# A change to a kernel

A Trainium2 kernel in Tile for eight cores. Each change is traced through the code before it is run; then its result is given, and at the end why.

## The inputs

From the reference program:

~~~python
D_MODEL = 1024
BATCH = 1
SEQ = 256
DEPTH = 2
CTX_LEN = 256
GRID_W = 64
GLA_HEADS = 4
GLA_DK = 64
GLA_DV = 128
GLA_KW = GLA_HEADS * GLA_DK
GLA_VW = GLA_HEADS * GLA_DV
DECAY_RANK = 16
GATE_NORMALIZER = 16.0
CHUNK = 64
CONV_CH = D_MODEL - GLA_VW
CONV_K = 3
MIX_W = GLA_VW + CONV_CH
PROJ_SIZES = (GLA_KW, GLA_KW, GLA_VW, GLA_VW, DECAY_RANK, DECAY_RANK, CONV_CH, CONV_CH, CONV_CH)
PROJ_W = sum(PROJ_SIZES)
D_FF = 2816
N_EXPERTS = 8
TOP_K = 2
D_FF_EXPERT = 3584
N_DENSE = (DEPTH + 1) // 2
N_MOE = DEPTH // 2
EPS = 1e-6
kernel_name = "hybrid_gla_shortconv_moe_dit"
_drawn_inputs = setup_float32
def setup_float32(seed: int = 0) -> dict:
    key = jax.random.key(0)
    ks = iter(jax.random.split(key, 32))
    nrm = lambda shape, scale: jax.random.normal(next(ks), shape, jnp.float32) * scale
    gain = lambda shape: 1.0 + nrm(shape, 0.02)
    d = D_MODEL
    return {
        "x": nrm((BATCH, SEQ, d), 1.0),
        "c": nrm((BATCH, d), 1.0),
        "ctx": nrm((BATCH, CTX_LEN, d), 1.0),
        "c_ctx": nrm((d,), 1.0),
        "w_mod": nrm((DEPTH, d, 6 * d), d ** -0.5),
        "b_mod": nrm((DEPTH, 6 * d), 0.02),
        "g_mix_pre": gain((DEPTH, d)),
        "g_mix_post": gain((DEPTH, d)),
        "w_in": nrm((DEPTH, d, PROJ_W), d ** -0.5),
        "w_decay": nrm((DEPTH, 2, DECAY_RANK, GLA_KW), DECAY_RANK ** -0.5),
        "b_decay": nrm((DEPTH, 2, GLA_KW), 0.5),
        "gla_norm": gain((DEPTH, GLA_DV)),
        "conv_w": nrm((DEPTH, CONV_K, CONV_CH), CONV_K ** -0.5),
        "w_out": nrm((DEPTH, MIX_W, d), MIX_W ** -0.5),
        "g_ffn_pre": gain((DEPTH, d)),
        "g_ffn_post": gain((DEPTH, d)),
        "w1": nrm((N_DENSE, d, D_FF), d ** -0.5),
        "w3": nrm((N_DENSE, d, D_FF), d ** -0.5),
        "w2": nrm((N_DENSE, D_FF, d), D_FF ** -0.5),
        "w_router": nrm((N_MOE, d, N_EXPERTS), d ** -0.5),
        "e_w1": nrm((N_MOE, N_EXPERTS, d, D_FF_EXPERT), d ** -0.5),
        "e_w3": nrm((N_MOE, N_EXPERTS, d, D_FF_EXPERT), d ** -0.5),
        "e_w2": nrm((N_MOE, N_EXPERTS, D_FF_EXPERT, d), D_FF_EXPERT ** -0.5),
    }
def setup_float32(seed=0):
    import zlib
    import numpy as np
    out = dict(_drawn_inputs(seed))
    spreads = {}
    factors = {'gla_norm': 4.047}
    for name, (base, spread) in spreads.items():
        noise = np.random.default_rng([zlib.crc32(name.encode()), seed]).standard_normal(out[name].shape)
        drawn = base * np.exp(spread * noise) if base else spread * noise
        out[name] = __import__('jax').numpy.asarray(drawn.astype(out[name].dtype))
    for name, factor in factors.items():
        out[name] = (out[name] * factor).astype(out[name].dtype)
    return out
def setup_inputs():
    return {k: jnp.asarray(v).astype(jnp.bfloat16) for k, v in setup_float32(0).items()}
~~~

## The kernel

This version passes the check below. Parts that the changes do not touch are left out, as marked.

~~~python
from contextlib import ExitStack
import ml_dtypes
import numpy as np
import concourse.bass as bass
from concourse import mybir
from concourse.kernels.custom_comms.mesh import (
    tile_mesh_allgather_device,
    tile_mesh_alltoall_device,
)
FP32 = mybir.dt.float32
BF = mybir.dt.bfloat16
I32 = mybir.dt.int32
# ... lines 13 to 16 left out
G8 = [list(range(8))]
SET6 = "natural_log_exp_and_others"
EPS = 1e-6
RB = 57344
# ... lines 21 to 32 left out
def _consts():
# ... lines 34 to 37 left out
    mask1 = np.ones((128, 2, 256))
# ... lines 39 to 47 left out
    cmb64 = (p[:, None] % 64 == p[None, :] % 64).astype(float)
    cmb32 = (p[:, None] % 32 == p[None, :] % 32).astype(float)
    iota = np.ascontiguousarray(np.broadcast_to(np.arange(256)[None, :], (128, 256)))
    f = (p < 64).astype(float)
    b = 1.0 - f
# ... lines 53 to 59 stand in the diff
        for q in range(16):
            k, sg_ = q // 2, q % 2
            if sg_ == (j % 64) // 32 and k // 4 == j // 64:
# ... lines 63 to 69 stand in the diff
    out = outs[0]
    ctx = ExitStack()
    with ctx:
# ... lines 73 to 84 left out
        P1 = ctx.enter_context(tc.sbuf_pool(name="persist", bufs=1))
        AR = ctx.enter_context(tc.sbuf_pool(name="arena", bufs=1))
        T1 = ctx.enter_context(ExitStack())
        T = T1.enter_context(tc.sbuf_pool(name="temps", bufs=1))
        PX = ctx.enter_context(ExitStack())
        PS = PX.enter_context(tc.psum_pool(name="ps", bufs=8))
        def ps(shape, dt=FP32, name="ps"):
            return PS.tile(shape, dt, name=name, tag="ps")
        def ar(shape, dt, off, name):
            return AR.tile(shape, dt, offset=off, name=name)
        def dep(inst, on, cls):
            tc.add_manual_dep(
                inst.ins, on.ins.name, mybir.DependencyInfo(cls, mybir.DependencyReason.DATA), reason="order"
            )
        Sync, NoSync = mybir.DependencyClass.Sync, mybir.DependencyClass.NoSync
        chain = []
        gates = []
# ... lines 102 to 111 left out
        xt = ar([128, 4, 1024], BF, RB + 12288, "xt")
        crow = P1.tile([28, 128], BF, name="crow")
        rows = T.tile([128, 128], BF, name="rows")
# ... lines 115 to 122 stand in the diff
        wmod0 = ar([128, 8, 768], BF, RB, "wmod0")
# ... lines 124 to 173 left out
        for nh in range(2):
# ... lines 175 to 185 left out
        wr = T.tile([128, 8, 8], BF, name="wr")
# ... lines 187 to 191 left out
        wout0 = load_wout(0, RB + 35328)
        fw13 = ar([128, 2, 8, 352], BF, RB + 55296, "fw13")
        wmod1 = ar([128, 8, 768], BF, 43008, "wmod1")
# ... lines 195 to 200 left out
        def load_layer0():
            load_fw13(1)
            for k in range(4):
                load(
# ... lines 205 to 210 stand in the diff
        load_fw13(0)
# ... lines 212 to 224 left out
        identb = cb[:, 0:128]
        onesb = cb[:, 128:256]
        ustrict = cb[:, 256:384]
        mask1 = cm[:, 0:512]
        mask2 = cm[:, 512:640].rearrange("p (g i) -> p g i", g=4)
# ... lines 230 to 235 stand in the diff
        cT = P1.tile([128, 28], FP32, name="cT")
# ... lines 237 to 246 left out
        sc = P1.tile([128, 4, 8], BF, name="sc")
        nc.vector.tensor_copy(sc[:, 0:2].rearrange("p s k -> p (s k)"), t_e[:])
# ... lines 249 to 268 stand in the diff
            return mods[:].rearrange("p r (j s) -> p (r j) s", s=2).rearrange("p (g k) s -> p g k s", g=6)
        def rstd(out_ap, ss, n):
            nc.scalar.activation(out_ap, ss, AF.Ln, scale=1.0 / n, bias=eps1)
            return nc.scalar.activation(out_ap, out_ap, AF.Exp, scale=-0.5)
# ... lines 273 to 275 left out
        def stats(s):
# ... lines 277 to 279 left out
            nc.vector.scalar_tensor_tensor(
                junk2[:], xt[:, 2 * s + 1, :], 1.0, xt[:, 2 * s + 1, :], ALU.mult, ALU.mult,
                accum_out=ss4[:, 2 * s + 1 : 2 * s + 2],
# ... lines 283 to 301 left out
        def evac_x(s, k):
# ... lines 303 to 305 left out
            else:
                nc.vector.tensor_scalar(
                    hT0[:, k, s, :], src, sc1[:, k, s : s + 1], sh1[:, k, s : s + 1], ALU.mult, ALU.add
                )
        stats(0)
# ... lines 311 to 317 stand in the diff
        nc.vector.tensor_copy(rowT[:], rt_ps[:])
# ... lines 319 to 333 left out
        def mixer(l, win, hS_w, hM_w, hM_r, early, window):
# ... lines 335 to 340 stand in the diff
                        nc.tensor.matmul(p[:, t, :], lhsT=hw(k, t), rhs=win[:, k, 0:width], start=(i == 0), stop=(i == 7))
            def proj(c0):
                p = ps([128, 256])
# ... lines 344 to 352 stand in the diff
                aT = T.tile([32, 256], BF, name=f"aT{s}")
# ... lines 354 to 360 stand in the diff
                if after is not None:
                    dep(i, after, NoSync)
                nc.scalar.activation(zt[:], zt[:], AF.Exp, scale=-1.0)
                return zt, nc.scalar.activation(zt[:], zt[:], AF.Ln, bias=1.0)
            def decay_sum(la, zt, s, after=None):
                i = nc.vector.tensor_tensor(la[:], la[:], zt[:], ALU.subtract)
                if after is not None:
                    dep(i, after, NoSync)
# ... lines 369 to 393 stand in the diff
            for i, w in enumerate((128, 64, 32)):
# ... lines 395 to 402 left out
            PB = PM.rearrange("p (b w) -> p b w", w=32)
# ... lines 404 to 415 stand in the diff
                n = e1 - e0
# ... lines 417 to 424 left out
            nc.scalar.activation(E[:, 2, :], D[:, 1, :], AF.Exp, scale=1.0 / 16)
            nc.scalar.activation(E[:, 3:5, :], D[:, 2:4, :], AF.Exp, scale=1.0 / 16)
# ... lines 427 to 436 stand in the diff
            vM = T.tile([128, 2, 128], BF, name="vM")
            nc.scalar.copy(vM[:], M_ps[:, :, 0:128])
            vS = T.tile([128, 2, 128], BF, name="vS")
            nc.scalar.copy(vS[:], S_ps[:, :, 0:128])
# ... lines 441 to 463 left out
                    blk(X1[r + w : r + 2 * w, jt, b0 : b0 + w], kb, li, 2 + li, b0 + w, b0 + 2 * w, b0, b0 + w)
# ... lines 465 to 472 stand in the diff
            Et_ps = ps([128, 2, 128], BF)
            for t in range(2):
                nc.tensor.transpose(Et_ps[:, t, :], EkS[:, 128 * t : 128 * t + 128], identb)
# ... lines 476 to 485 left out
            st = T.tile([128, 128], BF, name="st")
# ... lines 487 to 544 left out
        def row_source(srcs, after=None):
            n = len(srcs)
            tp = ps([16, 4, 128])
            for i, v in enumerate(srcs):
                nc.tensor.transpose(tp[:, i, :], v.rearrange("p k s -> p (k s)"), identf)
            rw = T.tile([16, 2, 4, 128], BF, name="rowsrc", tag="rowsrc")
            nc.scalar.copy(rw[:, 0, 0:n], tp[:, 0:n])
            i = nc.vector.tensor_tensor(rw[:, 1, 0:n], tp[:, 0:n], rw[:, 0, 0:n], ALU.subtract)
# ... lines 553 to 564 stand in the diff
                        )
                        dep(mm, pe, NoSync)
# ... lines 567 to 572 stand in the diff
            if plus1:
                nc.vector.scalar_tensor_tensor(t[:], mods[:, g], 1.0, gb, ALU.add, ALU.mult)
            else:
# ... lines 576 to 603 stand in the diff
            hw = width // halves
            for i in range(halves):
                sl_ = slice(hw * i, hw * i + hw)
                nc.vector.scalar_tensor_tensor(XS[:, sl_], t2[:, sl_], rr[:, 0:1], XS[:, sl_], ALU.mult, ALU.add)
# ... lines 608 to 629 stand in the diff
                        cc.remote_dma_broadcast_einops(
                            flat[q], owns[q][:].rearrange("p n b t -> p (n b t)"), remote_sem=cc.sems[q], repeat="R p f -> S p R f"
# ... lines 632 to 637 stand in the diff
            return b // 2, 2 * n + b % 2
        def silu_table(after):
            dep(nc.scalar.preload_act_table_set("silu_and_others"), after, NoSync)
        GG1 = T.tile([128, 512], FP32, name="GG1")
        SC2 = T.tile([128, 512], FP32, name="SC2")
        SH2 = T.tile([128, 512], FP32, name="SH2")
        GG2 = ar([128, 512], FP32, RB + 8192, "GG2")
        SC1b = ar([128, 512], FP32, RB + 10240, "SC1b")
        SH1b = ar([128, 512], FP32, RB + 51712, "SH1b")
# ... lines 647 to 655 stand in the diff
            win0,
            lambda k, t: hT0[:, k, 0, 128 * t : 128 * t + 128],
            lambda k, t: hT0[:, k, bass.ds(m_pe, 1), 128 * t : 128 * t + 128].rearrange("p a t -> p (a t)"),
            lambda k: hT0[:, k, bass.ds(m_pe, 1), :].rearrange("p a t -> p (a t)"),
# ... lines 660 to 692 stand in the diff
            for f, fw in enumerate(FW):
                for w in range(2):
                    for i, k in enumerate(ks):
                        mm = nc.tensor.matmul(
# ... lines 697 to 702 left out
                        if half == 1:
                            first = first or mm
                if half == 1:
                    sl = T.tile([128, 512], FP32, name="sl", tag="w2", bufs=3)
                    last_silu = nc.scalar.activation(sl[:fw], fps[f, 0][:fw], AF.Silu)
                    nc.vector.tensor_tensor(ffu[:fw, f, :], fps[f, 1][:fw], sl[:fw], ALU.mult)
        mods1 = gather_mods(1, modown1)
        rw = row_source(
# ... lines 711 to 716 stand in the diff
        precv = ar([128, 8, 512], BF, RB + 28672, "precv")
        for s in range(8):
            p = ps([128, 512])
            for f, fw in enumerate((128, 128, 96)):
                for nh in range(2):
                    pe = nc.tensor.matmul(
# ... lines 723 to 727 left out
                        tile_position=(0, 64 * nh),
                    )
            if s % 2:
                act = nc.scalar.copy(psend[:, s, :], p[:])
            else:
# ... lines 733 to 749 stand in the diff
            nc.scalar.dma_start(
                out=xres[32 * dq : 32 * dq + 32, :], in_=res[64 * nh + 32 : 64 * nh + 64, 256 * half : 256 * half + 256]
# ... lines 752 to 754 left out
        for dst, lo in ((hM1, bass.ds(m_dve * 32, 32)), (hS1, slice(0, 32))):
# ... lines 756 to 764 left out
        wout1 = load_wout(1, RB + 57344)
        load_w2(0, 28672)
        load_w13(1, 0, 43008)
        GG1x, SC2x, SH2x = (T.tile([128, 512], FP32, name=n_)[:, 0:256] for n_ in ("GG1", "SC2", "SH2"))
        GG2x = P1.tile([128, 256], FP32, name="GG2x")
        rw = row_source(
            [
                combT(mods1, 4, gT(2, 1), True, "ct2")[:], combT(mods1, 2, gT(1, 1), False, "ct1")[:], mods1[:, 3],
# ... lines 773 to 782 stand in the diff
            return pre_
        Y, abt = [], []
        pre, mr1 = mixer(
# ... lines 786 to 790 left out
# ... lines 791 to 813 stand in the diff
        tpv = tp[:].rearrange("p b (n t) -> p b n t", n=4)
        HG = ar([128, 8, 8, 32], BF, RB, "HG")
        own = P1.tile([128, 4, 2, 32], BF, name="hown32")
        nc.vector.tensor_copy(own[:].rearrange("p n b t -> p b n t"), tpv)
        ownlo = P1.tile([128, 4, 2, 32], BF, name="hownlo")
# ... lines 819 to 832 stand in the diff
            cc.remote_dma_broadcast_einops(
                HGf, own[:].rearrange("p n b t -> p (n b t)"), remote_sem=cc.sems[0], repeat="R p f -> S p R f"
            )
# ... lines 836 to 842 stand in the diff
        T = ctx.enter_context(tc.sbuf_pool(name="moe", bufs=1, reuse_waits="tile"))
# ... lines 844 to 876 left out
        sel = T.tile([128, 2, 4], FP32, name="sel")
# ... lines 878 to 892 left out
        nc.vector.tensor_scalar(cnti[:, 1:3, :], cnt[:, 1:3, :], 1.0, None, ALU.add)
# ... lines 894 to 904 stand in the diff
        exi = nc.scalar.activation(dd[:], dd[:], AF.Exp)
        pre = nc.scalar.preload_act_table_set("silu_and_others")
        dep(pre, exi, NoSync)
# ... lines 908 to 912 left out
        wsel = T.tile([128, 2, 4], FP32, name="wsel")
# ... lines 914 to 917 left out
        _, ns = nc.values_load_multi_w_load_instructions(
# ... lines 919 to 924 left out
        sr1, sr2, sr3 = srs[0:4], srs[4:8], srs[8:12]
        hgs = {}
# ... lines 927 to 933 stand in the diff
                    nc.tensor.matmul(
                        gp[:, k2_, :].shape_from_register(sr1[e]),
# ... lines 936 to 940 left out
# ... lines 941 to 962 stand in the diff
            u = us.pop((e, f))
            for c in range(2):
                for nh in range(2):
# ... lines 966 to 971 left out
            if f == 6:
                for i in range(4):
                    if i % 2:
                        nc.scalar.copy(Yb[e][:, i, :], Y[i][:])
# ... lines 976 to 988 stand in the diff
                            ab[:, w, :].shape_from_register(sr1[e]),
                            lhsT=w13e[e, w][:, k, 128 * f : 128 * f + 128],
                            rhs=hgs[e][:, k, :].shape_from_register(sr1[e]),
# ... lines 992 to 1006 left out
# ... lines 1007 to 1037 stand in the diff
        s1 = T.tile([128, 1], FP32, name="s1")
        nc.scalar.activation(jk[:], y, AF.Square, accum_out=s1[:])
# ... lines 1040 to 1052 stand in the diff
~~~

## The check

Each version is built for the chip and then run in the instruction-level simulator with its race detector on. The run must end, and the outputs must be finite and agree with the reference within bounds. A version can fail by a data race, a semaphore race, a deadlock, NaN or inf, wrong values, a read of memory that it has not written, or a refusal by the build. The simulator fills memory that was never written with NaN and refuses most reads of bytes that still belong to an earlier tile. Tile gives a tile its slot at its first write; tiles of one tag take their slots in the order in which the code first writes them, while other ready work may be reordered; a deadlock over slots is found when the kernel is built.

## Change 1, to the kernel above

~~~diff
--- before.py
+++ after.py
@@ -53,7 +53,8 @@
     sg = (f - b) / 16.0
     cols = np.stack([f / 16, b / 16, -b, sg, -sg, EPS + 0 * f, 64 * EPS + 0 * f, -1 + 0 * f], axis=1)
     cf = np.concatenate([ident, cols], axis=1)
-    cg = np.concatenate([cmb64, cmb32], axis=1)
+    cmb16 = ((p[:, None] % 16 == p[None, :] % 16) & (p[:, None] // 64 == p[None, :] // 64)).astype(float)
+    cg = np.concatenate([cmb64, cmb32, cmb16], axis=1)
     sel64 = np.zeros((128, 4, 128))
     sel32 = np.zeros((128, 2, 128))
     for j in range(128):
@@ -63,7 +64,12 @@
                 sel64[q, k % 4, j] = 1.0
             if sg_ == 1 and k // 2 == j // 32:
                 sel32[q, k % 2, j] = 1.0
-    cs = np.concatenate([sel64.reshape(128, 512), sel32.reshape(128, 256)], axis=1)[0:16]
+    sel16 = np.zeros((128, 2, 128))
+    for j in range(128):
+        for k in range(8):
+            if k // 2 == (j // 16) % 4:
+                sel16[2 * k + 1, k % 2, j] = 1.0
+    cs = np.concatenate([sel64.reshape(128, 512), sel32.reshape(128, 256), sel16.reshape(128, 256)], axis=1)[0:16]
     return [v.astype(ml_dtypes.bfloat16) for v in (cb, cm, iota, cs)] + [v.astype(np.float32) for v in (cf, cg)]
 def kernel(tc, ins, outs):
     nc = tc.nc
@@ -115,8 +121,8 @@
         cb = P1.tile([128, 384], BF, name="cb")
         cm = T.tile([128, 640], BF, name="cm")
         cf = P1.tile([128, 136], FP32, name="cf")
-        cg = P1.tile([128, 256], FP32, name="cg")
-        csel = ar([16, 768], BF, RB + 53760, "csel")
+        cg = P1.tile([128, 384], FP32, name="cg")
+        csel = ar([16, 1024], BF, 55296, "csel")
         iotab = P1.tile([128, 256], BF, name="iotab")
         io4 = P1.tile([128, 4], FP32, name="io4")
         fl = T.tile([128, 2], FP32, name="fl")
@@ -205,6 +211,7 @@
                     wmod1[:, 2 * k : 2 * k + 2, :],
                     ins["w_mod"][1, 256 * k : 256 * k + 256].rearrange("(k p) c -> p k c", p=128),
                 )
+        def load_fw2():
             load(fw2[:, 0:2, :], ins["w2"][0, 0:256, :].rearrange("(k p) c -> p k c", p=128))
             load(fw2[0:96, 2, :], ins["w2"][0, 256:352, :])
             load(wr[:], ins["w_router"][0].rearrange("(k p) e -> p k e", p=128))
@@ -230,6 +237,7 @@
         identf = cf[:, 0:128]
         cmb64 = cg[:, 0:128]
         cmb32 = cg[:, 128:256]
+        cmb16 = cg[:, 256:384]
         maskf16, maskb16, nmaskb, sg, nsg, eps1, epsc, mone = (cf[:, 128 + i : 129 + i] for i in range(8))
         ct_ps = ps([128, 28], BF)
         nc.tensor.transpose(ct_ps[:], crow[:], identb[0:28, 0:28])
@@ -249,20 +257,26 @@
         nc.vector.tensor_tensor(
             sc[:, 2:4].rearrange("p s k -> p (s k)"), t_e[:], sc[:, 0:2].rearrange("p s k -> p (s k)"), ALU.subtract
         )
-        def compute_mods(l, wmod):
+        def compute_mods(l, wmod, after=None):
             mp = ps([128, 6, 4])
             for j in range(6):
                 for k in range(8):
-                    nc.tensor.matmul(
+                    mm = nc.tensor.matmul(
                         mp[:, j, :], lhsT=wmod[:, k, 128 * j : 128 * j + 128], rhs=sc[:, :, k], start=(k == 0), stop=(k == 7)
                     )
+                    if after is not None:
+                        dep(mm, after, NoSync)
+            return mp
+        def own_mods(l, mp, after=None):
             own = P1.tile([128, 12], FP32, name=f"modown{l}")
             ov_ = own[:].rearrange("p (j s) -> p j s", s=2)
-            nc.vector.tensor_tensor(
+            i = nc.vector.tensor_tensor(
                 ov_, mp[:, :, 0:2], cT[:, 16 + 6 * l : 22 + 6 * l].unsqueeze(2).to_broadcast([128, 6, 2]), ALU.add
             )
+            if after is not None:
+                dep(i, after, NoSync)
             nc.vector.tensor_tensor(ov_, ov_, mp[:, :, 2:4], ALU.add)
-            return own, mp
+            return own
         def gather_mods(l, own):
             mods = P1.tile([128, 8, 12], FP32, name=f"mods{l}")
             tile_mesh_allgather_device(tc, mods[:], own[:], "R p f -> S p R f", replica_groups=G8)
@@ -311,7 +325,7 @@
         for k in range(8):
             transpose_x(0, k)
         stats(1)
-        mods0 = gather_mods(0, compute_mods(0, wmod0)[0])
+        mods0 = gather_mods(0, own_mods(0, compute_mods(0, wmod0)))
         rt_ps = ps([128, 128], BF)
         nc.tensor.transpose(rt_ps[:], rows[:], identb)
         rowT = P1.tile([128, 128], FP32, name="rowT")
@@ -335,6 +349,8 @@
             bd = rowT[:, 84 + l : 85 + l]
             M_ps = ps([128, 2, 160])
             S_ps = ps([128, 2, 224])
+            if l == 1:
+                warm(10, rcm, M_ps[:].rearrange("p a b -> p (a b)"))
             def proj_tok(p, hw, width):
                 for t in range(2):
                     for i, k in enumerate(KORD):
@@ -344,9 +360,11 @@
                 for i, k in enumerate(KORD):
                     nc.tensor.matmul(p[:], lhsT=win[:, k, c0 : c0 + 128], rhs=hM_r(k), start=(i == 0), stop=(i == 7))
                 return p
-            def decay_z(p, s):
+            def decay_z(p, s, after=None):
                 a_ = T.tile([128, 2, 32], BF, name=f"a{s}")
-                nc.vector.tensor_copy(a_[:], p[:, :, 128:160])
+                i = nc.vector.tensor_copy(a_[:], p[:, :, 128:160])
+                if after is not None:
+                    dep(i, after, NoSync)
                 aT_ps = ps([32, 2, 128], BF)
                 for t in range(2):
                     nc.tensor.transpose(aT_ps[:, t, :], a_[:, t, :], identb)
@@ -354,7 +372,7 @@
                 nc.vector.tensor_copy(aT[:], aT_ps[:].rearrange("p a b -> p (a b)"))
                 z_ps = ps([128, 256])
                 nc.tensor.matmul(z_ps[:], lhsT=wdec[:, l, :], rhs=aT[:], start=True, stop=True)
-                return z_ps
+                return z_ps, i
             def decay_ln(z_ps, s, after=None):
                 zt = T.tile([128, 256], FP32, name=f"zt{s}", tag=f"zt{s}")
                 i = nc.scalar.activation(zt[:], z_ps[:], AF.Abs, bias=bd)
@@ -369,25 +387,24 @@
                 C = T.tile([128, 256], FP32, name=f"C{s}", tag=f"C{s}")
                 nc.vector.tensor_tensor_scan(C[:], onesb[:, 0:1].to_broadcast([128, 256]), la[:], 0.0, ALU.mult, ALU.add)
                 bias2 = T.tile([128, 1], FP32, name=f"bias{s}")
-                nc.vector.scalar_tensor_tensor(la[:], la[:], nmaskb, C[:], ALU.mult, ALU.add)
+                i = nc.vector.scalar_tensor_tensor(la[:], la[:], nmaskb, C[:], ALU.mult, ALU.add)
                 nc.vector.tensor_tensor(bias2[:], C[:, 255:256], maskb16 if s == "M" else maskf16, ALU.mult)
-                return la, bias2
+                return la, bias2, i
+            if l == 0:
+                proj_tok(S_ps, hS_w, 224)
             proj_tok(M_ps, hM_w, 160)
-            zM = decay_z(M_ps, "M")
-            proj_tok(S_ps, hS_w, 224)
-            zS = decay_z(S_ps, "S")
+            zM, _ = decay_z(M_ps, "M")
             srcs = early()
-            zS = decay_z(S_ps, "S")
             ztM, lnM = decay_ln(zM, "M")
             laM = T.tile([128, 256], FP32, name="laM")
             nc.vector.tensor_scalar(laM[:], zM[:], bd, 0.0, ALU.add, ALU.min)
-            PMt, biasM = decay_sum(laM, ztM, "M")
+            PMt, biasM, pmi = decay_sum(laM, ztM, "M")
             PM = PMt[:]
-            laS = T.tile([128, 256], FP32, name="laS")
-            nc.vector.tensor_scalar(laS[:], zS[:], bd, 0.0, ALU.add, ALU.min)
             q_ps = proj(288)
+            if l == 1:
+                proj_tok(S_ps, hS_w, 224)
             k_ps = proj(160)
-            ztS, _ = decay_ln(zS, "S", lnM)
+            zS, aSi = decay_z(S_ps, "S", pmi)
             k2 = T.tile([128, 256], FP32, name="k2", tag="k2")
             nc.scalar.copy(k2[:], k_ps[:])
             D = T.tile([128, 4, 256], FP32, name="D", tag="D")
@@ -404,12 +421,14 @@
             nc.vector.tensor_tensor(
                 D[:, 0, :].rearrange("p (b w) -> p b w", w=32), PB, PB[:, :, 15:16].to_broadcast([128, 8, 32]), ALU.subtract
             )
-            nc.vector.tensor_scalar(D[:, 0, :], D[:, 0, :], 640.0, -640.0, ALU.min, ALU.max)
+            dmax = nc.vector.tensor_scalar(D[:, 0, :], D[:, 0, :], 640.0, -640.0, ALU.min, ALU.max)
+            laS = T.tile([128, 256], FP32, name="laS")
+            dep(nc.vector.tensor_scalar(laS[:], zS[:], bd, 0.0, ALU.add, ALU.min), dmax, NoSync)
             E = T.tile([128, 6, 256], FP32, name="E", tag="E")
             qh = T.tile([128, 5, 256], BF, name="qh")
             def products(e0, e1):
                 n = e1 - e0
-                nc.vector.tensor_tensor(
+                return nc.vector.tensor_tensor(
                     qh[:, e0:e1], E[:, e0:e1, :], q_ps[:].unsqueeze(1).to_broadcast([128, n, 256]), ALU.mult
                 )
             def kproducts(e0, e1):
@@ -427,10 +446,12 @@
             products(2, 5)
             nc.scalar.activation(E[:, 1, :], D[:, 0, :], AF.Exp, scale=sg)
             expd = nc.scalar.activation(E[:, 5, :], D[:, 0, :], AF.Exp, scale=nsg)
+            ztS, _ = decay_ln(zS, "S", expd)
             kproducts(2, 5)
             products(1, 2)
             qprod = kproducts(5, 6)
             dep(nc.scalar.activation(E[:, 0, :], PM, AF.Exp, scale=sg, bias=biasM[:]), expd, NoSync)
+            dep(products(0, 1), qprod, NoSync)
             send = T.tile([128, 8, 2, 32], BF, name="mixsend")
             def tok8(ap):
                 return ap.rearrange("p (s t) -> p s t", t=32)
@@ -465,8 +486,7 @@
             for b0 in range(0, 256, 32):
                 jt, r = b0 // 128, b0 % 128
                 blk(X2[r : r + 32, jt, :], kb, 3, 1, b0, b0 + 32, b0, b0 + 32)
-            PSt, biasS = decay_sum(laS, ztS, "S", qprod)
-            products(0, 1)
+            PSt, biasS, _ = decay_sum(laS, ztS, "S", qprod)
             rw = row_source(srcs, qprod) if srcs else None
             EkS = T.tile([128, 256], BF, name="EkS")
             nc.scalar.activation(EkS[:], PSt[:], AF.Exp, scale=nsg, bias=biasS[:])
@@ -553,12 +573,12 @@
             if after is not None:
                 dep(i, after, NoSync)
             return rw
-        def row_consts(rw, outs_, wide, pe, engs):
+        def row_consts(rw, outs_, wide, pe, engs, cbase=None):
             nb = 4 if wide else 2
             for i, o in enumerate(outs_):
                 p = ps([128, nb, 128])
                 for b in range(nb):
-                    c0 = 128 * b if wide else 512 + 128 * b
+                    c0 = 128 * b + (0 if wide else cbase[i])
                     for q in range(2):
                         mm = nc.tensor.matmul(
                             p[:, b, :], lhsT=csel[:, c0 : c0 + 128], rhs=rw[:, q, i, :], start=(q == 0), stop=(q == 1)
@@ -567,6 +587,12 @@
                 eng, after = engs[i % 2]
                 fn = nc.scalar.copy if eng == "act" else nc.vector.tensor_copy
                 dep(fn(o, p[:].rearrange("p b c -> p (b c)")), after, NoSync)
+            return mm
+        def warm(n, after, p):
+            for _ in range(n):
+                mm = nc.tensor.matmul(p, lhsT=identb, rhs=mask1[:, 0 : p.shape[-1]], start=True, stop=True)
+                dep(mm, after, NoSync)
+                after = mm
         def combT(mods, g, gain, plus1, name):
             t = T.tile([128, 8, 2], FP32, name=name, bufs=2)
             gb = gain.unsqueeze(2).to_broadcast([128, 8, 2])
@@ -576,28 +602,33 @@
                 nc.vector.tensor_tensor(t[:], mods[:, g], gb, ALU.mult)
             return t
         def pre_norm(resv, SC, width, act, dve):
-            st = T.tile([128, 4], FP32, name="st4", bufs=2)
+            st = T.tile([128, 2, 4], FP32, name="st4", bufs=2)
             jk = T.tile([128, width], BF, name="jk", tag="jk")
-            dep(nc.scalar.activation(jk[:], resv, AF.Square, accum_out=st[:, 3:4]), act, NoSync)
+            dep(nc.scalar.activation(jk[:], resv, AF.Square, accum_out=st[:, 0, 3:4]), act, NoSync)
             XS = T.tile([128, width], FP32, name="XS", tag="w2", bufs=3)
             dep(nc.vector.tensor_tensor(XS[:], resv, SC, ALU.mult), dve, NoSync)
             return st, XS
-        def norm_chain(y, GG, SC, SH, cmb, width, resv, pre, out_half, halves, hdt=BF):
+        def norm_chain(ys, GG, SC, SH, cmb, width, resv, pre, out_half, halves, fill, hdt=BF):
             st, XS = pre
             jk = T.tile([128, width], BF, name="jk", tag="jk")
-            nc.scalar.activation(jk[:], y, AF.Square, accum_out=st[:, 0:1])
             t = T.tile([128, width], FP32, name="tn", tag="w2", bufs=3)
-            nc.vector.tensor_tensor(t[:], y, GG, ALU.mult)
             hb = T.tile([128, width], hdt, name="hb", tag="hb")
-            nc.vector.scalar_tensor_tensor(hb[:], t[:], 2.0, resv, ALU.mult, ALU.mult, accum_out=st[:, 1:2])
-            nc.scalar.activation(jk[:], t[:], AF.Square, accum_out=st[:, 2:3])
+            t2 = T.tile([128, width], FP32, name="tn2", tag="w2", bufs=3)
+            for i in range(2):
+                v = slice(width // 2 * i, width // 2 * (i + 1))
+                nc.vector.tensor_tensor(t[:, v], ys[i], GG[:, v], ALU.mult)
+                nc.scalar.activation(jk[:, v], ys[i], AF.Square, accum_out=st[:, i, 0:1])
+                nc.vector.scalar_tensor_tensor(
+                    hb[:, v], t[:, v], 2.0, resv[:, v], ALU.mult, ALU.mult, accum_out=st[:, i, 1:2]
+                )
+                nc.scalar.activation(jk[:, v], t[:, v], AF.Square, accum_out=st[:, i, 2:3])
+                nc.gpsimd.tensor_tensor(t2[:, v], t[:, v], SC[:, v], ALU.mult)
             sp = ps([128, 4])
-            nc.tensor.matmul(sp[:], lhsT=cmb, rhs=st[:], start=True, stop=True)
+            nc.tensor.matmul(sp[:], lhsT=cmb, rhs=st[:, 0, :], start=True, stop=False)
+            fill(nc.tensor.matmul(sp[:, 0:3], lhsT=cmb, rhs=st[:, 1, 0:3], start=False, stop=True))
             rr = T.tile([128, 8], FP32, name="rr", bufs=2)
             rstd(rr[:, 0:1], sp[:, 0:1], 1024)
             nc.vector.tensor_copy(rr[:, 4:8], sp[:])
-            t2 = T.tile([128, width], FP32, name="tn2", tag="w2", bufs=3)
-            nc.gpsimd.tensor_tensor(t2[:], t[:], SC, ALU.mult)
             nc.vector.scalar_tensor_tensor(rr[:, 3:4], rr[:, 6:7], rr[:, 0:1], rr[:, 5:6], ALU.mult, ALU.add)
             nc.vector.scalar_tensor_tensor(rr[:, 3:4], rr[:, 3:4], rr[:, 0:1], rr[:, 7:8], ALU.mult, ALU.add)
             last = rstd(rr[:, 1:2], rr[:, 3:4], 1024)
@@ -608,22 +639,20 @@
             for i in range(halves):
                 sl_ = slice(hw * i, hw * i + hw)
                 hi = nc.vector.scalar_tensor_tensor(hb[:, sl_], XS[:, sl_], rr[:, 1:2], SH[:, sl_], ALU.mult, ALU.add)
-                if i == halves - 1:
-                    upd = nc.vector.scalar_tensor_tensor(resv, t[:], rr[:, 0:1], resv, ALU.mult, ALU.add)
-                    dep(upd, hi, NoSync)
-                out_half(i, hb)
+                hi = out_half(i, hb) or hi
+            upd = nc.vector.scalar_tensor_tensor(resv, t[:], rr[:, 0:1], resv, ALU.mult, ALU.add)
+            dep(upd, hi, NoSync)
             return last, upd
-        def gather_half(recv, hook=None):
+        def gather_half(recv, hook):
             owns = [T.tile([128, 2, 2, 64], BF, name=f"hown{i}", tag=f"hown{i}") for i in range(2)]
             def f(i, hb):
                 tp = ps([128, 2, 128], BF)
                 for b in range(2):
                     pe = nc.tensor.transpose(tp[:, b, :], hb[:, 256 * i + 128 * b : 256 * i + 128 * b + 128], identb)
-                nc.vector.tensor_copy(owns[i][:].rearrange("p n b t -> p b n t"), tp[:].rearrange("p b (n t) -> p b n t", n=2))
+                ow = nc.vector.tensor_copy(owns[i][:].rearrange("p n b t -> p b n t"), tp[:].rearrange("p b (n t) -> p b n t", n=2))
                 if i == 0:
                     return
-                if hook is not None:
-                    hook.append(pe)
+                hook.append(pe)
                 flat = [t_[:].rearrange("p r k t -> p r (k t)") for t_ in recv]
                 with tc.collective(replica_groups=G8, shared_outs=flat, sems=2) as cc:
                     for q in range(2):
@@ -632,6 +661,7 @@
                         )
                     for q in range(2):
                         cc.wait_inc(cc.sems[q], 16, acquire=[flat[q]])
+                return ow
             return f
         def pk(k):
             n, b = k // 4, k % 4
@@ -647,9 +677,12 @@
         res = T.tile([128, 512], FP32, name="res")
         def early0():
             return [combT(mods0, 4, gT(2, 0), True, "ct2")[:], combT(mods0, 2, gT(1, 0), False, "ct1")[:], mods0[:, 3]]
+        ys0 = []
         def window0(rw, pe, act, dve):
             dep(nc.vector.tensor_copy(res[:], xr[:]), dve, NoSync)
-            row_consts(rw, [SC2[:], GG1[:], SH2[:]], True, pe, (("act", act), ("dve", dve)))
+            mm = row_consts(rw, [SC2[:], GG1[:], SH2[:]], True, pe, (("act", act), ("dve", dve)))
+            ys0.extend(ps([128, 256]) for _ in range(2))
+            warm(6, mm, ys0[1][:])
             return pre_norm(res[:], SC2[:], 512, act, dve)
         pre, mr0 = mixer(
             0,
@@ -660,33 +693,39 @@
             early0,
             window0,
         )
-        def w_out_mm(mr, wout):
-            y = ps([128, 512])
+        def w_out_mm(mr, wout, ys):
             first = None
-            for i in range(8):
-                a, h = i // 4, i % 4
-                for q in range(4):
-                    nh, s_ = q // 2, q % 2
-                    mm = nc.tensor.matmul(
-                        y[32 * q : 32 * q + 32, :],
-                        lhsT=mr[:, 2 * h + s_, 32 * a : 32 * a + 32],
-                        rhs=wout[:, i, 512 * nh : 512 * nh + 512],
-                        start=(i == 0),
-                        stop=(i == 7),
-                        tile_position=(0, 32 * q),
-                    )
-                    first = first or mm
-            return y, first
-        y0, first = w_out_mm(mr0, wout0)
+            for half in range(2):
+                for i in range(8):
+                    a, h = i // 4, i % 4
+                    for q in range(4):
+                        nh, s_ = q // 2, q % 2
+                        c0 = 512 * nh + 256 * half
+                        mm = nc.tensor.matmul(
+                            ys[half][32 * q : 32 * q + 32, :],
+                            lhsT=mr[:, 2 * h + s_, 32 * a : 32 * a + 32],
+                            rhs=wout[:, i, c0 : c0 + 256],
+                            start=(i == 0),
+                            stop=(i == 7),
+                            tile_position=(0, 32 * q),
+                        )
+                        first = first or mm
+            return [y_[:] for y_ in ys], first
+        y0, first = w_out_mm(mr0, wout0, ys0)
         gates.append(first)
         load_layer0()
         hT1 = [ar([128, 8, 4, 64], BF, RB + 12288 + 4096 * i, f"hT1_{i}") for i in range(2)]
-        last, upd = norm_chain(y0[:], GG1[:], SC2[:], SH2[:], cmb64, 512, res[:], pre, gather_half(hT1), 2)
+        tph, mp1 = [], []
+        last, upd = norm_chain(
+            y0, GG1[:], SC2[:], SH2[:], cmb64, 512, res[:], pre, gather_half(hT1, tph), 2,
+            lambda pe: mp1.append(compute_mods(1, wmod1, pe)),
+        )
         silu_table(last)
-        modown1, mp1 = compute_mods(1, wmod1)
+        modown1 = own_mods(1, mp1[0], upd)
         ffu = T.tile([128, 3, 512], BF, name="ffu", tag="E")
         FW = (128, 128, 96)
         fps = {(f, w): ps([128, 512]) for f in range(3) for w in range(2)}
+        warm(9, tph[0], fps[2, 1][:])
         first = None
         for half in range(2):
             ks = [k for k in range(8) if pk(k)[0] == half]
@@ -711,6 +750,7 @@
             [combT(mods1, 1, gT(0, 1), True, "ct2")[:], combT(mods0, 5, gT(3, 0), False, "ct1")[:], mods1[:, 0]]
         )
         gates.append(first)
+        load_fw2()
         win1 = load_win(1, RB + 73728)
         load_w13(0, 0, 0)
         psend = ar([128, 8, 512], BF, RB + 20480, "psend")
@@ -733,17 +773,24 @@
                 dve = nc.vector.tensor_copy(psend[:, s, :], p[:])
         dep(nc.scalar.preload_act_table_set(SET6), last_silu, NoSync)
         tile_mesh_alltoall_device(tc, precv[:], psend[:], "R p S f -> S p R f", replica_groups=G8)
-        row_consts(rw, [SC1b[:], GG2[:], SH1b[:]], True, pe, (("act", act), ("dve", dve)))
+        mm = row_consts(rw, [SC1b[:], GG2[:], SH1b[:]], True, pe, (("act", act), ("dve", dve)))
         pre = pre_norm(res[:], SC1b[:], 512, act, dve)
-        y = ps([128, 512])
-        for q in range(8):
-            mm = nc.tensor.matmul(y[:], lhsT=identb, rhs=precv[:, q, :], start=(q == 0), stop=(q == 7))
-            if q == 0:
-                gates.append(mm)
+        ys = [ps([128, 256]) for _ in range(2)]
+        warm(16, mm, ys[1][:])
+        for half in range(2):
+            for q in range(8):
+                mm = nc.tensor.matmul(
+                    ys[half][:], lhsT=identb, rhs=precv[:, q, 256 * half : 256 * half + 256], start=(q == 0), stop=(q == 7)
+                )
+                if half == 0 and q == 0:
+                    gates.append(mm)
         load_w13(0, 1, 14336)
         hT2 = [ar([128, 8, 4, 64], BF, RB + 4096 * i, f"hT2_{i}") for i in range(2)]
         tph = []
-        last, upd = norm_chain(y[:], GG2[:], SC1b[:], SH1b[:], cmb64, 512, res[:], pre, gather_half(hT2, tph), 2)
+        last, upd = norm_chain(
+            [y_[:] for y_ in ys], GG2[:], SC1b[:], SH1b[:], cmb64, 512, res[:], pre, gather_half(hT2, tph), 2,
+            lambda pe: None,
+        )
         xres = P1.tile([128, 256], FP32, name="xres")
         for dq in range(4):
             nh, half = dq // 2, dq % 2
@@ -773,10 +820,10 @@
                 combT(mods1, 5, gT(3, 1), False, "ct1")[:],
             ]
         )
-        row_consts(rw, [SC2x, GG1x, SH2x, GG2x[:]], False, tph[0], (("act", last), ("dve", upd)))
+        rcm = row_consts(rw, [SC2x, GG1x, SH2x, GG2x[:]], False, tph[0], (("act", last), ("dve", upd)), (512, 512, 512, 768))
         def window1(rw, pe, act, dve):
             Y.extend(ps([128, 512], name=f"Y{i}") for i in range(4))
-            abt.extend(ps([128, 2, 256], name=f"abt{i}") for i in range(2))
+            abt.extend(ps([128, 2, 256], name=f"abt{i}") for i in range(3))
             pre_ = pre_norm(xres[:], SC2x, 256, act, dve)
             for t_ in abt:
                 dep(nc.vector.memset(t_[:], 0.0), dve, NoSync)
@@ -791,23 +838,26 @@
             lambda: None,
             window1,
         )
-        y = ps([128, 256])
-        for i in range(8):
-            a, h = i // 4, i % 4
-            for dq in range(4):
-                mm = nc.tensor.matmul(
-                    y[32 * dq : 32 * dq + 32, :],
-                    lhsT=mr1[:, 2 * h + 1, 32 * a : 32 * a + 32],
-                    rhs=wout1[:, i, 256 * dq : 256 * dq + 256],
-                    start=(i == 0),
-                    stop=(i == 7),
-                    tile_position=(0, 32 * dq),
-                )
-                if i == 0 and dq == 0:
-                    gates.append(mm)
+        for half in range(2):
+            for i in range(8):
+                a, h = i // 4, i % 4
+                for dq in range(4):
+                    mm = nc.tensor.matmul(
+                        Y[half][32 * dq : 32 * dq + 32, 0:128],
+                        lhsT=mr1[:, 2 * h + 1, 32 * a : 32 * a + 32],
+                        rhs=wout1[:, i, 256 * dq + 128 * half : 256 * dq + 128 * half + 128],
+                        start=(i == 0),
+                        stop=(i == 7),
+                        tile_position=(0, 32 * dq),
+                    )
+                    if half == 0 and i == 0 and dq == 0:
+                        gates.append(mm)
         load_w13(1, 1, RB + 43008)
         h_out = []
-        norm_chain(y[:], GG1x, SC2x, SH2x, cmb32, 256, xres[:], pre, lambda i, h: h_out.append(h), 1, FP32)
+        _, upd = norm_chain(
+            [y_[:, 0:128] for y_ in Y[0:2]], GG1x, SC2x, SH2x, cmb32, 256, xres[:], pre, lambda i, h: h_out.append(h), 1,
+            lambda pe: None, FP32,
+        )
         tp = ps([128, 2, 128])
         for b in range(2):
             nc.tensor.transpose(tp[:, b, :], h_out[0][:, 128 * b : 128 * b + 128], identf)
@@ -819,14 +869,15 @@
         nc.vector.tensor_tensor(
             ownlo[:].rearrange("p n b t -> p b n t"), tpv, own[:].rearrange("p n b t -> p b n t"), ALU.subtract
         )
-        lt_ps = ps([8, 32])
+        lt_ps = Y[3][0:8, 0:32]
         for i, o in enumerate((own, ownlo)):
             for k in range(8):
                 nc.tensor.matmul(
-                    lt_ps[:], lhsT=wr[:, k, :], rhs=o[:, k // 2, k % 2, :], start=(i == 0 and k == 0), stop=(i == 1 and k == 7)
+                    lt_ps, lhsT=wr[:, k, :], rhs=o[:, k // 2, k % 2, :], start=(i == 0 and k == 0), stop=(i == 1 and k == 7)
                 )
         lt = P1.tile([8, 32], FP32, name="lt")
-        nc.vector.tensor_copy(lt[:], lt_ps[:])
+        lti = nc.vector.tensor_copy(lt[:], lt_ps)
+        dep(upd, lti, NoSync)
         ltall = P1.tile([8, 8, 32], FP32, name="ltall")
         HGf = HG[:].rearrange("p r k t -> p r (k t)")
         with tc.collective(replica_groups=G8, shared_outs=[HGf, ltall[:]], sems=2) as cc:
@@ -836,7 +887,7 @@
             inc = cc.remote_dma_broadcast_einops(ltall[:], lt[:], remote_sem=cc.sems[1], repeat="R p t -> S p R t")
             cc.wait_inc(cc.sems[0], 16, acquire=[HGf])
             cc.wait_inc(cc.sems[1], inc, acquire=[ltall[:]])
-        gpt = [ps([128, 2, 256], name=f"gpt{i}") for i in range(2)]
+        gpt = [ps([128, 2, 256], name="gpt")]
         for t_ in gpt:
             nc.vector.memset(t_[:], 0.0)
         T1.close()
@@ -894,11 +945,13 @@
         pos = T.tile([128, 2, 4], FP32, name="pos")
         nc.vector.tensor_copy(pos[:], pos_ps[:, 0:2, :])
         Pm = [T.tile([128, 2, 256], BF, name=f"Pm{e}") for e in range(4)]
-        def onehot(e, dst, scale):
+        def onehot(e, dst, scale, after=None):
             for t in range(2):
-                nc.vector.tensor_scalar(
+                i = nc.vector.tensor_scalar(
                     dst[:, t, :], iotab[:], pos[:, t, e : e + 1], scale[:, t, e : e + 1], ALU.is_equal, ALU.mult
                 )
+                if after is not None:
+                    dep(i, after, NoSync)
         onehot(0, Pm[0], sel)
         dd = T.tile([128, 2], FP32, name="dd")
         nc.vector.tensor_tensor(dd[:], m8[:, :, 1], m8[:, :, 0], ALU.subtract)
@@ -927,7 +980,7 @@
         def gather(e, kk):
             if kk == 0:
                 hgs[e] = T.tile([128, 8, 256], BF, name="hg", bufs=2)
-            gp = gpt[kk % 2]
+            gp = (gpt + abt)[kk] if e == 0 else gpt[0]
             for k2_ in range(2):
                 k = 2 * kk + k2_
                 for t in range(2):
@@ -941,22 +994,32 @@
             if kk % 2:
                 nc.scalar.copy(hgs[e][:, 2 * kk : 2 * kk + 2, :], gp[:])
             else:
-                nc.vector.tensor_copy(hgs[e][:, 2 * kk : 2 * kk + 2, :], gp[:])
+                ev.append(nc.vector.tensor_copy(hgs[e][:, 2 * kk : 2 * kk + 2, :], gp[:]))
+        ev = []
         for kk in range(4):
             gather(0, kk)
+        for e in range(1, 4):
+            onehot(e, Pm[e], sel, ev[-1])
         for t_ in Y[2:4]:
-            nc.vector.memset(t_[:], 0.0)
-        for e in range(1, 4):
-            onehot(e, Pm[e], sel)
+            dep(nc.vector.memset(t_[:], 0.0), ev[1], NoSync)
+        xres2 = T.tile([128, 256], FP32, name="xres2")
+        for q in range(4):
+            for t in range(2):
+                nc.scalar.dma_start(
+                    out=xres2[64 * t + 16 * q : 64 * t + 16 * q + 16, :], in_=xres[32 * q + 16 * t : 32 * q + 16 * t + 16, :]
+                )
         PT = [T.tile([128, 2, 256], BF, name=f"PT{e}") for e in range(4)]
         def make_pt(e):
             Pw = T.tile([128, 2, 256], BF, name="Pw", bufs=2)
-            onehot(e, Pw, wsel)
-            g = gpt[e % 2][:].rearrange("p a b -> p (a b)").bitcast(BF)[:, 0:512].rearrange("p (c x) -> p c x", c=2)
+            onehot(e, Pw, wsel, ev[1])
+            g = gpt[0][:].rearrange("p a b -> p (a b)").bitcast(BF)[:, 0:512].rearrange("p (c x) -> p c x", c=2)
             for t in range(2):
                 for c in range(2):
                     nc.tensor.transpose(g[:, c, 128 * t : 128 * t + 128], Pw[:, t, 128 * c : 128 * c + 128], identb)
-            nc.scalar.copy(PT[e][:], g)
+            for c in range(2):
+                nc.scalar.copy(
+                    PT[e][:, c].rearrange("p (t s a) -> p t s a", t=2, s=8), g[:, c].rearrange("p (s t a) -> p t s a", s=8, t=2)
+                )
         Yb = [T.tile([128, 4, 512], BF, name=f"Yb{e}") for e in range(4)]
         us = {}
         def phase2(e, f):
@@ -976,13 +1039,15 @@
                     else:
                         nc.vector.tensor_copy(Yb[e][:, i, :], Y[i][:])
         pend = []
+        nab = 0
         for e in range(4):
             if e == 1:
                 load_w13(3, 1, 0)
             if e == 2:
                 load_w2(3, 14336)
             for f in range(7):
-                ab = abt[f % 2]
+                ab = abt[nab % 3]
+                nab += 1
                 for w in range(2):
                     for k in range(8):
                         nc.tensor.matmul(
@@ -1007,31 +1072,34 @@
         for p in pend:
             phase2(*p)
         dep(nc.scalar.preload_act_table_set(SET6), last_silu, NoSync)
-        qsend = T.tile([128, 8, 256], BF, name="qsend", tag="hg", bufs=2)
+        qsend = T.tile([128, 2, 1024], BF, name="qsend", tag="hg", bufs=2)
         qrecv = T.tile([128, 8, 256], BF, name="qrecv", tag="hgt")
-        for s2 in range(4):
-            p = (abt + gpt)[s2]
-            for s in range(2):
-                S = 2 * s2 + s
-                for e in range(4):
-                    for c in range(2):
-                        for dq in range(4):
-                            o = p[32 * dq : 32 * dq + 32, s, :]
-                            r = Yb[e][:, 2 * c + dq // 2, 256 * (dq % 2) : 256 * (dq % 2) + 256]
-                            nc.tensor.matmul(
-                                o,
-                                lhsT=PT[e][:, c, 32 * S : 32 * S + 32],
-                                rhs=r,
-                                start=(e == 0 and c == 0),
-                                stop=(e == 3 and c == 1),
-                                tile_position=(0, 32 * dq),
-                            )
-            if s2 % 2:
-                nc.scalar.copy(qsend[:, 2 * s2 : 2 * s2 + 2, :], p[:])
-            else:
-                nc.vector.tensor_copy(qsend[:, 2 * s2 : 2 * s2 + 2, :], p[:])
-        tile_mesh_alltoall_device(tc, qrecv[:], qsend[:], "R p S f -> S p R f", replica_groups=G8)
-        y = gpt[0][:].rearrange("p a b -> p (a b)")[:, 0:256]
+        z = [p[:].rearrange("p a b -> p (a b)") for p in (abt + gpt)]
+        for t in range(2):
+            for nh in range(2):
+                order = [(0, 0), (0, 1)] + [(e, c) for e in range(1, 4) for c in (1, 0)]
+                for e, c in order:
+                    o, r = z[2 * t + nh], Yb[e][:, 2 * c + nh, :]
+                    if c:
+                        o, r = o.shape_from_register(sr2[e]), r.shape_from_register(sr2[e])
+                    nc.tensor.matmul(
+                        o, lhsT=PT[e][:, c, 128 * t : 128 * t + 128], rhs=r, start=((e, c) == (0, 0)), stop=((e, c) == (3, 0))
+                    )
+                if nh:
+                    nc.scalar.copy(qsend[:, t, 512:1024], z[2 * t + 1])
+                else:
+                    nc.vector.tensor_copy(qsend[:, t, 0:512], z[2 * t])
+        with tc.collective(replica_groups=G8, shared_outs=[qrecv[0:64], qrecv[64:128]], sems=2) as cc:
+            incs = [
+                cc.remote_dma_broadcast_einops(
+                    qrecv[64 * t : 64 * t + 64], qsend[:, t, :], remote_sem=cc.sems[t],
+                    rearrange="R (S a) (q f) -> S (q a) R f", sizes={"q": 4, "S": 8},
+                )
+                for t in range(2)
+            ]
+            for t in range(2):
+                cc.wait_inc(cc.sems[t], incs[t], acquire=[qrecv[64 * t : 64 * t + 64]])
+        y = Y[0][:, 0:256]
         for r in range(8):
             nc.tensor.matmul(y, lhsT=identb, rhs=qrecv[:, r, :], start=(r == 0), stop=(r == 7))
         jk = T.tile([128, 256], BF, name="jk2")
@@ -1040,13 +1108,13 @@
         t1 = T.tile([128, 256], FP32, name="t1")
         nc.vector.tensor_tensor(t1[:], y, GG2x[:], ALU.mult)
         sp1 = abt[0][:, 0, 0:1]
-        nc.tensor.matmul(sp1, lhsT=cmb32, rhs=s1[:], start=True, stop=True)
+        nc.tensor.matmul(sp1, lhsT=cmb16, rhs=s1[:], start=True, stop=True)
         rf = T.tile([128, 1], FP32, name="rf")
         rstd(rf[:], sp1, 1024)
         fin = T.tile([128, 256], BF, name="fin")
-        nc.vector.scalar_tensor_tensor(fin[:], t1[:], rf[:], xres[:], ALU.mult, ALU.add)
+        nc.vector.scalar_tensor_tensor(fin[:], t1[:], rf[:], xres2[:], ALU.mult, ALU.add)
         frecv = T.tile([128, 8, 256], BF, name="frecv")
         tile_mesh_allgather_device(tc, frecv[:], fin[:], "R p f -> S p R f", replica_groups=G8)
-        ov = out[0, :, :].rearrange("(r t) (q d) -> q t r d", t=32, q=4)
-        for dq in range(4):
-            (nc.sync, nc.scalar)[dq % 2].dma_start(out=ov[dq], in_=frecv[32 * dq : 32 * dq + 32, :, :])
+        ov = out[0, :, :].rearrange("(r t a) (q d) -> t q a r d", t=2, a=16, q=4)
+        for i in range(8):
+            (nc.sync, nc.scalar)[i % 2].dma_start(out=ov[i // 4, i % 4], in_=frecv[16 * i : 16 * i + 16, :, :])
~~~

### Trace

1. The hunks, in order.
   - Constants: `cg` grows to 384 columns (`cmb16`) and `cs` to 1024 (`sel16`). `csel` moves from `RB + 53760` to arena byte 55296.
   - `load_fw2` is split off and called after a later gate.
   - `compute_mods` and `own_mods` are split, with order edges.
   - Mixer: the S projection and S decay move, `products(0, 1)` comes earlier, and layer 1 warms `M_ps`.
   - `row_consts` takes `cbase`. `warm` is new.
   - `norm_chain` works in halves, with `st` from `pre_norm` as [128,2,4]. `upd` moves last.
   - `w_out` writes two half tiles. The FFN output is summed in two halves.
   - Layer 1: three `abt`, one `gpt`. `Y[0:2]` serve as w_out outputs and `Y[3]` holds the router logits.
   - MoE: `gather` over four banks for e=0, permuted `PT`, `xres2`, `qsend` [128,2,1024], a two-semaphore exchange, and a new output layout.

2. `csel = ar([16, 1024], BF, 55296, ...)` takes 2048 bytes, 55296..57344, and ends at `RB`. `wmod1` takes 8*768*2 = 12288 from 43008 and ends at 55296, so those two do not meet. `load_w13(1, 0, 43008)` is different. The offsets 0, 14336, 28672, 43008 and the use of `w13e[e, w]` (8 k blocks, 7*128 columns, 2 bytes) give 14336 bytes, so it covers 43008..57344 and `csel` with it. The load is written before `rcm = row_consts(...)`, which still reads `lhsT=csel[:, c0 : c0 + 128]`. Does it destroy the selectors or lock up?

3. A tile's release depends on all of its accessors, the layer-1 `row_consts` included. The load is that tile's first write, so it gets its bytes only after those matmuls. Do those matmuls wait for the load? They need `rw` (from `mods1`, `rowT`), `tph[0]`, and evacuation after `last` and `upd`. All of these come from earlier code, and none uses expert weights. `win1` and `wout1` are requested before this load. The load is merely delayed, and no cycle shows. The body of `load` is left out, so its chain edges cannot be read; a chain that holds only later loads cannot hold `rcm`. The overlap closes as a delay, with some doubt.

4. Selectors. `row_source` transposes "p (k s)", so row 2k+1 is sample 1. `sel16[2*k+1, k%2, j]` is set where k//2 == (j//16)%4, so partition j = 64t+16q+a gets columns of quarter q. `cbase` (512,512,512,768) plus 128 plus 128 reaches at most 1024. `GG2x` is used only at the end, in that layout.

5. Mixer, layer 0. First writes in the ps tag are S_ps, M_ps, aT(M), z(M), q, k, aT(S), z(S). That is eight, with aT(M) freed early. `zS` is released after Abs (behind `expd`) and `laS` (behind `dmax`). Does `expd` need `zS`? `expd` reads `D[:, 0]`, built from `PM`, so no. `products(0, 1)` follows the write of `E[:, 0, :]` and an edge from `qprod`, and `qprod` needs `E[:, 5]` and `k_ps`. `decay_sum` for S follows `qprod`. No cycle. Every caller unpacks the new tuples.

6. `warm` writes `M_ps` as [128,320], `ys0[1]` as 256, `fps[2, 1]` as 512 and `ys[1]` as 256, with `mask1` 512 wide, bf16 and still inside `T1`. Is old data added to later sums? The first real matmul in each bank has `start=True`. The Trainium skill's page on PSUM says that clears the bits over the bank and the quadrants written, and then overwrites. In `M_ps`, t=1 starts only after t=0 is complete, and clearing bits does not change data. In `ys[half]`, the four `tile_position` groups lie in different quadrants.

7. `norm_chain`. Writers of `st`: [:,0,3] by `pre_norm`, [:,i,0..2] by the loop. The matmul over `st[:, 0, :]` reads four written columns, and the second reads `st[:, 1, 0:3]`, three written ones. No matmul with `stop=True` writes column 3 of `sp`. The same PSUM page states that last_mm has no observable effect on hardware, so there the value stands. The GpSimd product reads `t` and `SC`, both SBUF. Tag "w2" has three slots for XS, tn and tn2. `upd` follows `hi`, which becomes `ow` where the callback returns it.

8. Slots around FFN 0: ys0[1], ys0[0], sp, mp1, tp, tp, then fps[2,1] and five more. ys0, sp and tp free during the norm. mp1 frees at `own_mods`, which waits for `upd`, and none of these waits for an fps tile. `load_fw2` runs behind `first`, a FFN-up matmul that does not read `fw2`; the down matmuls follow.

9. Layer 1 tail. `window1` takes three abt, then Y0, Y1, sp, tp and Y3 = 8 tiles, and sp and tp are freed. gpt then leaves one slot, which Y2 takes later. If routing tiles between (`pos_ps`) take a slot, they must pass through that single one; most of those lines are left out. The visible copy `pos` ends `pos_ps` before Y2's memset. `Y[3]` gets the logits first and is zeroed after `ev[1]`; Tile orders the memset behind the `lt` read.

10. `dep(upd, lti, NoSync)` makes an earlier-traced instruction follow a later one. Does `lti` need `upd`? The path is `lti`, logits matmuls, `own`/`ownlo`, `tp`, `hb`, `hi`. None reads `xres` after `upd`. The edge is drawn at compile time, and since this path does not need `upd`, the forward edge gives no cycle. Readers of the updated `xres` come later, as `xres2`.

11. MoE. For e=0, `(gpt + abt)[kk]` covers four zeroed banks. For e>=1 only `gpt[0]` is used, serially. `nab % 3` rotates over 28 trips: 0, 1, 2, ..., 27%3 = 0. `ev` holds two entries after the four gathers, so `ev[1]` exists at each use. `PT` column 128t+16s+a takes token 32s+16t+a.

12. Combine. z[2t+nh] is abt0, abt1, abt2, gpt0, each [128,512], one bank. (0,0) starts at full width and (3,0) ends at full width; c=1 terms use `sr2[e]`. The making of `srs` and the use of `sr2` in `phase2` are left out; the zeroed Y[2:4] fits a width that skips an empty second half, whose one-hot rows are zero. `y = Y[0][:, 0:256]` follows the copy of Y[0] into Yb.

13. Exchange. The source partition is (S a) = 16S+a, free (q f); the destination is 64t+16q+a. The Trainium skill's DMA page warns that a non-leading dim stepping partitions mis-addresses. Here (q a) mixes a free and a partition dim. How the helper splits it is not shown, but it returns its own count, and each wait uses `incs[t]` on its own semaphore, so no count is shared. `xres2` row 64t+16q+a comes from `xres` row 32q+16t+a. `cmb16` sums the four q with equal a and t. The output view `ov[i // 4, i % 4]` is [16,8,256], equal to `frecv[16i:16i+16]`.

14. Weighing. Layouts, tuple returns, slots and semaphores agree. The riskiest new access is the layer-1 read of `csel` under `load_w13(1, 0, 43008)`. It closes because that load waits for the release of `csel`, which follows `rcm`, and `rcm` needs none of the later loads. Smaller doubts are the single routing slot and the helper's split of (q a). No printed line yields a definite fault, so the forecast is a pass.

Verdict before the run: it passes the check (chance of passing: 73 in 100).

### Result

The version passed the check.

## Why change 1 passed

A near version read memory that it had not written, or went out of bounds:

~~~text
concourse.bass_interp.WorkerFailure: Worker process crashed during simulation: 1 (exit code 1), 2 (exit code 1), 3 (exit code 1), 4 (exit code 1), 5 (exit code 1), 7 (exit code 1), 8 (exit code 1)
Worker 1 raised RuntimeError: Attempt to read data for psum tensor ps_1269 (id: 76) accessed memory that's potentially conflicting with
- ps_1045 (line 98, id: 57)
- ps_1253 (line 98, id: 73)
~~~

From that version to this one (the hunks that bear on the fault; 7 others are left out):

~~~diff
--- before.py
+++ after.py
@@ -394,5 +396,4 @@
             zM, _ = decay_z(M_ps, "M")
             srcs = early()
-            zS = decay_z(S_ps, "S")
             ztM, lnM = decay_ln(zM, "M")
             laM = T.tile([128, 256], FP32, name="laM")
@@ -588,8 +589,7 @@
                 dep(fn(o, p[:].rearrange("p b c -> p (b c)")), after, NoSync)
             return mm
-        def warm(n, after):
-            p = ps([128, 512])
+        def warm(n, after, p):
             for _ in range(n):
-                mm = nc.tensor.matmul(p[:], lhsT=identb, rhs=mask1, start=True, stop=True)
+                mm = nc.tensor.matmul(p, lhsT=identb, rhs=mask1[:, 0 : p.shape[-1]], start=True, stop=True)
                 dep(mm, after, NoSync)
                 after = mm
@@ -818,5 +821,5 @@
             ]
         )
-        warm(8, row_consts(rw, [SC2x, GG1x, SH2x, GG2x[:]], False, tph[0], (("act", last), ("dve", upd)), (512, 512, 512, 768)))
+        rcm = row_consts(rw, [SC2x, GG1x, SH2x, GG2x[:]], False, tph[0], (("act", last), ("dve", upd)), (512, 512, 512, 768))
         def window1(rw, pe, act, dve):
             Y.extend(ps([128, 512], name=f"Y{i}") for i in range(4))
~~~

The easiest place to break was the first use of `S_ps` in layer 1. The new mixer projects S early only under `if l == 0:`. In layer 1 it does so after `q_ps = proj(288)`, through `if l == 1:` and `proj_tok(S_ps, hS_w, 224)`. It holds because the only remaining S decay, `zS, aSi = decay_z(S_ps, "S", pmi)`, comes after that projection, so `a_` copies written columns.

The near version kept `zS = decay_z(S_ps, "S")` right after `srcs = early()`. No printed hunk moves the projections, so in layer 1 that copied `p[:, :, 128:160]` of a tile that nothing had yet written. The bytes still belonged to earlier tiles, which the simulator refuses. The rule comes from the check and the message.

The message names only tiles; the identity is likely, and the counts fit. If ps_1253 is the last `row_consts` tile, four matmuls, one copy, the warm tile, eight warm matmuls, `M_ps` and `S_ps` give 1269. Ids 73 to 76 then are that tile, the warm tile, `M_ps` and `S_ps`.

The kernel before the change also had that line, but there `proj_tok(S_ps, hS_w, 224)` stood unconditionally before it.

The trace in hindsight. The forecast was right. Steps 2 and 3 decided it: 43008 + 14336 = 57344, so the load covers `csel`, and its first write waits for the release. The pass settles, for the build and the simulator, that this gives neither a deadlock nor a bad read, although the body of `load` is left out.

Step 5 counted first writes only for layer 0 and did not trace the layer-1 write of `S_ps` before its read, which is the place the near version broke. Step 6 took `start=True` for the `fps` matmuls, whose arguments are left out. Step 9's single routing slot and step 13's split of "(q a)" also rested on unprinted code; the result settles the first at the build and the second for the simulator, not for a chip.

To carry over. When a projection is moved under a per-layer condition, trace each layer separately and check that every read of its PSUM tile, leftover calls whose result is overwritten included, comes after that layer's first write.
